# A change to a kernel

A Trainium2 kernel in Tile. Each change is traced through the code before it is run; then its result is given, and at the end why.

## The inputs

From the reference program:

~~~python
D_MODEL = 1024
BATCH = 1
SEQ = 1024
DEPTH = 1
GRID_W = 64
CTX_LEN = 256
GLA_HEADS = 4
GLA_DK = 64
GLA_DV = 128
GLA_WIDTH = GLA_HEADS * GLA_DV
GATE_RANK = 16
GATE_NORMALIZER = 16.0
CHUNK = 64
POOL_WINDOWS = (2, 4, 8, 16)
POOL_GROUP = 128
POOL_WIDTH = POOL_GROUP * len(POOL_WINDOWS)
MIX_WIDTH = GLA_WIDTH + POOL_WIDTH
Q_COLS = GLA_HEADS * GLA_DK
K_COLS = GLA_HEADS * GLA_DK
V_COLS = GLA_WIDTH
G_COLS = GLA_WIDTH
A_COLS = 2 * GATE_RANK
P_COLS = POOL_WIDTH
OFF_K = Q_COLS
OFF_V = OFF_K + K_COLS
OFF_G = OFF_V + V_COLS
OFF_A = OFF_G + G_COLS
OFF_P = OFF_A + A_COLS
IN_COLS = OFF_P + P_COLS
N_GROUPS = 4
EXPERTS_PER_GROUP = 8
N_EXPERTS = N_GROUPS * EXPERTS_PER_GROUP
TOP_K_INNER = 2
D_EXPERT = 256
EPS = 1e-6
kernel_name = "hybrid_gla_pool_hmoe_prefix_dit"
_drawn_inputs = setup_inputs
def setup_inputs(seed: int = 0) -> dict:
    key = jax.random.key(seed)
    ks = jax.random.split(key, 24)
    f32 = jnp.float32
    def nrm(k, shape, s):
        return jax.random.normal(k, shape, f32) * s
    D = D_MODEL
    return {
        "x": nrm(ks[0], (BATCH, SEQ, D), 1.0),
        "c": nrm(ks[1], (BATCH, D), 1.0),
        "ctx": nrm(ks[2], (BATCH, CTX_LEN, D), 1.0),
        "c_ctx": nrm(ks[3], (D,), 1.0),
        "w_ada": nrm(ks[4], (DEPTH, D, 6 * D), D ** -0.5),
        "b_ada": nrm(ks[5], (DEPTH, 6 * D), 0.02),
        "norm1_g": 1.0 + nrm(ks[6], (DEPTH, D), 0.02),
        "w_in": nrm(ks[7], (DEPTH, D, IN_COLS), D ** -0.5),
        "w_decay": nrm(ks[8], (DEPTH, 2, GATE_RANK, GLA_HEADS * GLA_DK), GATE_RANK ** -0.5),
        "b_decay": nrm(ks[9], (DEPTH, 2, GLA_HEADS * GLA_DK), 0.1),
        "gla_norm_g": 1.0 + nrm(ks[10], (DEPTH, GLA_DV), 0.02),
        "w_pool": nrm(ks[11], (DEPTH, len(POOL_WINDOWS), POOL_GROUP, POOL_GROUP), POOL_GROUP ** -0.5),
        "pool_scale": 1.0 + nrm(ks[12], (DEPTH, POOL_WIDTH), 0.02),
        "w_out": nrm(ks[13], (DEPTH, MIX_WIDTH, D), MIX_WIDTH ** -0.5),
        "norm2_g": 1.0 + nrm(ks[14], (DEPTH, D), 0.02),
        "w_router_group": nrm(ks[15], (DEPTH, D, N_GROUPS), D ** -0.5),
        "w_router_expert": nrm(ks[16], (DEPTH, D, N_EXPERTS), D ** -0.5),
        "w_expert_in": nrm(ks[17], (DEPTH, N_EXPERTS, D, 2 * D_EXPERT), D ** -0.5),
        "w_expert_out": nrm(ks[18], (DEPTH, N_EXPERTS, D_EXPERT, D), D_EXPERT ** -0.5),
        "final_norm_g": 1.0 + nrm(ks[19], (D,), 0.02),
    }
def setup_inputs(seed=0):
    import zlib
    import numpy as np
    out = dict(_drawn_inputs(seed))
    spreads = {}
    factors = {}
    for name, (base, spread) in spreads.items():
        noise = np.random.default_rng([zlib.crc32(name.encode()), seed]).standard_normal(out[name].shape)
        drawn = base * np.exp(spread * noise) if base else spread * noise
        out[name] = __import__('jax').numpy.asarray(drawn.astype(out[name].dtype))
    for name, factor in factors.items():
        out[name] = (out[name] * factor).astype(out[name].dtype)
    return out
~~~

## The kernel

This version passes the check below. Parts that the changes do not touch are left out, as marked.

~~~python
import itertools
from contextlib import ExitStack
import concourse.bass as bass
import concourse.tile as tile
from concourse import mybir
from concourse.bass import ds
from concourse._compat import with_exitstack
F32 = mybir.dt.float32
F32R = mybir.dt.float32r
BF = mybir.dt.bfloat16
I32 = mybir.dt.int32
U32 = mybir.dt.uint32
AF = mybir.ActivationFunctionType
OP = mybir.AluOpType
AX = mybir.AxisListType
PSUM = bass.MemoryType.PSUM
DRAM = bass.MemoryType.DRAM
P = 128
D = 1024
NT = 8
NCT = 2
H = 4
E = 32
EPS = 1e-6
# ... lines 25 to 40 stand in the diff
BIG = 1.0e6
O_ID, O_MF, O_MB, O_CF, O_CB, O_DM, O_LE = (128 * j for j in range(7))
O_IND = 896
O_S2 = 898
O_TRI = 900
O_IO = 1028
O_I8 = 1156
O_TOK = 1164
O_RK = 1165
O_CP = O_RK + E
O_X = O_CP + E
O_TH = O_X + NX
O_TL = O_TH + NT
N_CST = O_TL + 1
def constants():
    import numpy as np
    s = np.arange(P)[:, None]
    t = np.arange(P)[None, :]
    c = np.zeros((P, N_CST), np.float32)
    half = P // 2
    c[:, O_ID:O_ID + P] = s == t
    c[:, O_MF:O_MF + P] = ((s <= t).astype(np.float32) - (s < half)) / 16.0
    c[:, O_MB:O_MB + P] = ((s >= t).astype(np.float32) - (s >= half)) / 16.0
    c[:, O_CF:O_CF + P] = (s > t) / 16.0
    c[:, O_CB:O_CB + P] = (s < t) / 16.0
    c[:, O_DM:O_DM + P] = 1.0 + (s == t)
    c[:, O_LE:O_LE + P] = s <= t
    c[:, O_IO:O_IO + P] = t
    c[:, O_TRI:O_TRI + P] = s < t
    c[:half, O_IND] = 1.0 / 16.0
    c[half:, O_IND + 1] = 1.0 / 16.0
    for j in range(4):
        c[32 * j, O_S2] = 1.0
        c[32 * j + 1, O_S2 + 1] = 1.0
    c[:, O_I8:O_I8 + 8] = np.arange(8)[None, :] - 1000.0
    c[:, O_TOK] = np.arange(P) + 1.0
    c[:, O_RK:O_RK + E] = PLACES
    c[:, O_CP:O_CP + E] = [CAPS[r] for r in PLACES]
    c[:, O_X:O_X + NX] = np.arange(NX)[None, :]
    c[:, O_TH:O_TH + NT] = 4 * np.arange(NT)[None, :] + s // 32
    c[:, O_TL] = np.arange(P) % 32
    inv = np.zeros((4, 16, 64), np.float32)
    for g, w in enumerate((2, 4, 8, 16)):
        lo = w // 2
        hi = w - 1 - lo
        cnt = []
        for n in (16, 64):
            i = np.arange(n)
            cnt.append(np.clip(i + hi + 1, 0, n) - np.clip(i - lo, 0, n))
        inv[g] = 1.0 / (cnt[0][:, None] * cnt[1][None, :]).astype(np.float32)
    return c, inv.reshape(4, 1024)
def row_bcast(ap_row, n, parts=P):
    return bass.AP(tensor=ap_row.tensor, offset=ap_row.offset, ap=[[0, parts], [1, n]])
@with_exitstack
def hybrid_layer(ctx, tc, x, c, ctx_in, c_ctx, w_ada, b_ada, norm1_g, w_in, w_decay, b_decay, gla_norm_g,
                 w_pool, pool_scale, w_out, norm2_g, w_rg, w_re, w_e_in, w_e_out, final_g, cst_d, inv_d, out):
    nc = tc.nc
    ve, sc, gp, te, sy = nc.vector, nc.scalar, nc.gpsimd, nc.tensor, nc.sync
    x = x[0]
    ctx_in = ctx_in[0]
    w_ada = w_ada[0]
    b_ada = b_ada[0]
    w_in = w_in[0]
    w_out = w_out[0]
    w_e_in = w_e_in[0]
    w_e_out = w_e_out[0]
    out = out[0]
    const = ctx.enter_context(tc.tile_pool(name="const", bufs=1))
    dram = ctx.enter_context(tc.tile_pool(name="scratch", bufs=1, space=DRAM))
    kvb_d = [dram.tile([P, 1280], F32, name=f"kvb_d{i}") for i in range(NT)]
    g_d = [dram.tile([P, 512], F32, name=f"g_d{i}") for i in range(NT)]
    mod_d = dram.tile([4096], F32, name="mod_d")
    h2_d = dram.tile([D, D], F32, name="h2_d")
    x2_d = dram.tile([D, D], F32, name="x2_d")
    tab_d = dram.tile([P, NX, 4], I32, name="tab_d")
    ident = const.tile([P, P], F32, name="ident")
# ... lines 117 to 126 left out
    rowp = phr.enter_context(tc.tile_pool(name="rowp", bufs=1, side="right"))
# ... lines 128 to 147 left out
    def split(hi, lo, src, en=ve):
        sc.activation(hi, src, AF.Copy)
        en.tensor_tensor(lo, src, hi.bitcast(F32), OP.subtract)
    ps = ctx.enter_context(tc.tile_pool(name="ps", bufs=1, space=PSUM))
    turn = {}
    def bank(*banks):
        turn[banks] = (turn.get(banks, -1) + 1) % len(banks)
        b = banks[turn[banks]]
        return ps.tile([P, 512], F32, name=f"bank{b}", tag=f"bank{b}")
# ... lines 157 to 160 left out
    def spread(dst, vec, k0):
        for j in range(4):
            te.matmul(dst[:, j * P:(j + 1) * P], lhsT=ident[0:8, k0 + j:k0 + j + 1].to_broadcast([8, P]), rhs=vec,
# ... lines 164 to 173 left out
    def load_split(pool, cols, tag, kper=2, w=w_in, bufs=4):
        n = sum(b - a for a, b in cols)
        his, los = [], []
        def step(kk):
# ... lines 178 to 184 left out
            hi = pool.tile([P, kper, n], F32R, name=tag + "h", tag=tag + "h", bufs=bufs)
            lo = pool.tile([P, kper, n], F32R, name=tag + "l", tag=tag + "l", bufs=bufs)
            split(hi, lo, raw)
            for j in range(kper):
                his.append(hi[:, j])
                los.append(lo[:, j])
# ... lines 191 to 203 left out
    def ada_row(b, g, k):
# ... lines 205 to 210 left out
        wt = rowp.tile([P, D], F32, name="wat", bufs=3)
        sy.dma_start(wt, w_ada[k * P:(k + 1) * P, D * g:D * (g + 1)])
        for j in range(4):
            te.matmul(acc[32 * j:32 * j + 32, 0:256], lhsT=cT[:, k, :], rhs=wt[:, 256 * j:256 * (j + 1)],
# ... lines 215 to 218 left out
    with tc.tile_pool(name="pp", bufs=2) as pp, \
# ... lines 220 to 234 left out
        def x_T(i, tags):
            xs = xts[i]
            for b in range(2):
                pt = bank(tags[(2 * i + b) % len(tags)])
                for j in range(4):
                    k = 4 * b + j
                    te.transpose(pt[:, j * P:(j + 1) * P], xs[:, k * P:(k + 1) * P], ident)
# ... lines 242 to 247 left out
        def ada_load(kp):
# ... lines 249 to 251 left out
            for kk in range(2):
                for s in range(2):
# ... lines 254 to 258 left out
                    wa[kp].append(t)
# ... lines 260 to 279 left out
        def wp_split(kp):
            hi = pp.tile([P, 2, 512], F32R, name="wph", bufs=4)
            lo = pp.tile([P, 2, 512], F32R, name="wpl", bufs=4)
            split(hi, lo, wraw[kp])
            for j in range(2):
                wph[2 * kp + j] = hi[:, j]
                wpl[2 * kp + j] = lo[:, j]
        def affine(en, k, lo, hi, t):
            en.tensor_scalar(hall[:, k, lo:hi], hall[:, k, lo:hi], Acol[:, t, k:k + 1], Scol[:, t, k:k + 1],
# ... lines 289 to 297 left out
        def pool_mm(acc, half, k, gs):
            hh, hl = ph_[half, k]
            for g in gs:
                cs = slice(g * P, (g + 1) * P)
                te.matmul(acc[g], lhsT=wph[k][:, cs], rhs=hh, start=(k == 0), stop=False)
                te.matmul(acc[g], lhsT=wpl[k][:, cs], rhs=hh, start=False, stop=False)
            for g in gs:
                cs = slice(g * P, (g + 1) * P)
# ... lines 306 to 314 left out
        sy.dma_start(ident, cst_d[:, 0:P])
# ... lines 316 to 327 left out
        te.transpose(pc[:, 0:16], cc, ident[:16, :16])
        te.transpose(pc[:, 16:44], vec, ident[:28, :28])
        ve.tensor_copy(cT[:, :, 0:2], pc[:, 0:16].rearrange("p (t k) -> p k t", t=2))
        ve.tensor_copy(vcol, pc[:, 16:44])
        ve.tensor_scalar(sccol, sccol, 1.0, None, op0=OP.add)
# ... lines 333 to 431 left out
    def pool_group(g):
        w = (2, 4, 8, 16)[g]
        lo = w // 2
# ... lines 435 to 440 left out
        gp.memset(cur[:, :, 0:lo], 0.0)
        gp.memset(cur[:, :, lo + 64:], 0.0)
        gp.tensor_copy(cur[:, :, lo:lo + 64], src.rearrange("p (r c) -> p r c", c=64))
        bufs = [b, a]
        d = 1
        while d < w:
# ... lines 447 to 451 left out
            else:
                nr = 16 + w
                r = bufs[0][:, 0:nr * 64].rearrange("p (r c) -> p r c", c=64)
                gp.memset(r[:, 0:lo], 0.0)
                gp.memset(r[:, lo + 16:], 0.0)
                gp.tensor_tensor(r[:, lo:lo + 16], cur[:, :, 0:64], cur[:, :, d:d + 64], OP.add)
# ... lines 458 to 515 left out
    def state_step(lo, n, i, prev, last):
        q = slice(lo, lo + 64)
# ... lines 518 to 525 left out
    with tc.tile_pool(name="kv", bufs=2) as kv:
# ... lines 527 to 537 left out
        def decay_in(n):
# ... lines 539 to 544 left out
            te.transpose(pa[0:33, 0:P], aext, ident)
# ... lines 546 to 652 left out
    iota, i8, tok0, places, caps, xnum, tokh, tokl = (csl[:, o - O_IO:o - O_IO + n] for o, n in
                                          ((O_IO, P), (O_I8, 8), (O_TOK, 1), (O_RK, E), (O_CP, E), (O_X, NX), (O_TH, NT), (O_TL, 1)))
# ... lines 655 to 657 left out
    def logit_part(src):
        pt = bank(6, 4, 5)
        for j in range(4):
            te.transpose(pt[:, j * P:(j + 1) * P], src[:, j * P:(j + 1) * P], ident)
# ... lines 662 to 667 left out
    def out_proj(i, w):
# ... lines 669 to 672 left out
        (gp if i and w is not wo else ve).tensor_tensor(hl, src, hh.bitcast(F32), OP.subtract)
        return bank(2) if w is wo else bank(0, 2), (hh, hl)
    with tc.tile_pool(name="qp", bufs=2) as qp:
# ... lines 676 to 685 left out
        def router_cols():
            pt = bank(6, 4, 5)
            te.transpose(pt[:, 0:24], rows, ident[:24, :24])
# ... lines 689 to 715 left out
        def qk_T(i):
# ... lines 717 to 719 left out
            for dst, src in ((s["q"], s["qb"]), (s["k"], s["kb"])):
                pt = bank(6, 4, 5)
                for h in range(H):
                    te.transpose(pt[:, h * P:(h + 1) * P], src[:, h * P:(h + 1) * P], ident)
                if src is s["qb"]:
                    sc.activation(dst, pt, AF.Copy)
                else:
                    ve.tensor_copy(dst, pt)
        def scores(i):
            s = at[i]
            pf, pbk = bank(0), bank(1)
            for d, dst in ((1, pbk), (0, pf)):
                for h in range(H):
                    te.matmul(dst[:, h * P:(h + 1) * P], lhsT=s["k"][64 * d:64 * d + 64, h * P:(h + 1) * P],
                              rhs=s["q"][64 * d:64 * d + 64, h * P:(h + 1) * P], start=True, stop=True)
            am = s["a"] = qp.tile([P, H, P], F32, name="am", bufs=1)
            sc.activation(am.rearrange("p h t -> p (h t)"), pbk, AF.Copy)
            ve.copy_predicated(am, mle[:, None, :].to_broadcast([P, H, P]), pf.rearrange("p (h t) -> p h t", h=H))
            (ve if i < 2 else gp).tensor_tensor(am, am, dmask[:, None, :].to_broadcast([P, H, P]), OP.mult)
        def mix_heads(i):
            s = at[i]
            po = bank(7)
            for h in range(H):
                hsl = slice(h * P, (h + 1) * P)
                te.matmul(po[:, hsl], lhsT=s["q"][:, hsl], rhs=dS[:, i, h], start=True, stop=False)
                te.matmul(po[:, hsl], lhsT=s["a"][:, h], rhs=s["v"][h], start=False, stop=True)
            og = s["o"] = qp.tile([P, H, P], F32, name="og", bufs=1)
            sc.activation(og.rearrange("p h t -> p (h t)"), po, AF.Square)
            ss = qp.tile([P, H], F32, name="oss")
            ve.tensor_reduce(ss, og, AX.X, OP.add)
            rms_rstd(ss, ss, H, float(P))
            ve.tensor_tensor(og, po.rearrange("p (h t) -> p h t", h=H), ss[:, :, None].to_broadcast([P, H, P]), OP.mult)
            (ve if i < 2 else gp).tensor_tensor(og, og, s["g"].rearrange("p (h t) -> p h t", h=H), OP.mult)
        def mix_out(i):
            pt = bank(6, 4, 5)
            for h in range(H):
                te.transpose(pt[:, h * P:(h + 1) * P], at[i]["o"][:, h], ident)
            sc.activation(mix[:, i, 0:4], pt.rearrange("p (h t) -> p h t", h=H), AF.Copy)
        def out0(i):
            ts_ = slice(i * P, (i + 1) * P)
            xr = qp.tile([P, 512], F32, name="xr")
            sy.dma_start(xr, x[ts_, 0:512])
            po, hs = out_proj(i, wo)
            tokproj(po, hs, wo)
            x2 = at[i]["x2"] = qp.tile([P, 512], F32, name="x2h")
            ve.tensor_tensor(x2, po, gta[:, 0:512], OP.mult)
            ve.tensor_tensor(x2, x2, xr, OP.add)
            sy.dma_start(x2_d[ts_, 0:512], x2)
            sc.activation(xr, x2, AF.Square, accum_out=ss0[:, i:i + 1])
        def logit0(i):
            pt = logit_part(at[i]["x2"])
            xT = qp.tile([P, 4, P], F32, name="xT")
            sc.activation(xT, pt.rearrange("p (j t) -> p j t", j=4), AF.Copy)
            at[i]["xT"] = xT
        def logit0_mm(i):
            sc.activation(lga[:, i], logit_mm(0, at[i]["xT"]), AF.Copy)
        with tc.manual_schedule(engines={mybir.EngineType.PE}):
            qk_rows(0)
            router_cols()
            for half in range(2):
                pool_mix(half)
            router_bias()
            stages = ((mix_out, 3), (mix_heads, 2), (scores, 1), (qk_T, 0), (logit0_mm, 6), (logit0, 5), (out0, 4))
            for n in range(NT + 6):
                if n + 1 < NT:
                    qk_rows(n + 1)
                if n < 4:
                    wo_steps[n]()
                if n == 3:
                    sc.dma_start(gta, row_bcast(mod_d[0:D], D))
                if n == 6:
                    sc.dma_start(shm, row_bcast(mod_d[D:2 * D], D))
                    sc.dma_start(scm, row_bcast(mod_d[2 * D:3 * D], D))
                    for b in range(2):
                        ns = slice(b * 512, (b + 1) * 512)
                        n2b = qp.tile([P, 512], F32, name="xr")
                        sc.dma_start(n2b, row_bcast(norm2_g[0, ns], 512))
                        ve.scalar_tensor_tensor(scm[:, ns], scm[:, ns], 1.0, n2b, op0=OP.add, op1=OP.mult)
                for stage, lag in stages:
                    if 0 <= n - lag < NT:
                        stage(n - lag)
    phs.close()
# ... lines 802 to 808 stand in the diff
    nxm = late.tile([P, 1], I32, name="nxm")
    one = late
    w1p = ctx.enter_context(tc.tile_pool(name="w1p", bufs=1, side="right"))
    ohall = one.tile([P, NT, 2, E], F32, name="ohall")
    ohb = one.tile([P, NT, E], BF, name="ohb")
    wgt = one.tile([P, NT, 2], F32, name="wgt")
    posall = one.tile([P, NT, 2], F32, name="posall")
    tok = one.tile([P, NT], F32, name="tok")
    rst = one.tile([P, NT], F32, name="rst")
    for i in range(NT):
        gp.tensor_scalar(tok[:, i:i + 1], tok0, i * P - 1 - BIG, None, op0=OP.add)
    ph2 = ExitStack()
    op = ph2.enter_context(tc.tile_pool(name="op", bufs=2))
    rt = ph2.enter_context(tc.tile_pool(name="rt", bufs=1))
    x2b = [op.tile([P, D], F32, name=f"x2b{j}", bufs=1) for j in range(3)]
    h2b = [op.tile([P, D], F32, name=f"h2b{j}", bufs=1) for j in range(2)]
    xTb = [op.tile([P, 4, P], F32, name=f"xTb{j}", bufs=1) for j in range(2)]
    tsum = bank(7)[:, 0:6 * E]
    iota_b = one.tile([P, P], BF, name="iota_b")
    gp.tensor_copy(iota_b, iota)
    tot = one.tile([P, E], BF, name="tot")
    def first(t, val, top, n):
        for i in range(val.shape[1]):
            ve.scalar_tensor_tensor(t[:, i], val[:, i], top[:, i], i8[:, 0:n], op0=OP.is_ge, op1=OP.mult)
    def route(a, b):
        m = b - a
        rs = slice(a, b)
        def tl(name, *shape):
            return rt.tile([P, m, *shape], F32, name=name, tag=name)
        lg = lga[:, rs]
        gm = tl("gm", 1)
        ve.tensor_reduce(gm[:, :, 0], lg[:, :, 0:4], AX.X, OP.max)
        G = tl("G", 4)
        first(G, lg[:, :, 0:4], gm, 4)
        mn = tl("mn", 2)
        ve.tensor_reduce(mn[:, :, 0], G, AX.X, OP.min)
        ve.tensor_tensor(G, i8[:, None, 0:4].to_broadcast([P, m, 4]), mn[:, :, 0:1].to_broadcast([P, m, 4]), OP.is_equal)
        gsel = tl("gsel", 4, 8)
        ve.tensor_tensor(gsel, lg[:, :, 4:36].rearrange("p i (g e) -> p i g e", g=4),
                         G[:, :, :, None].to_broadcast([P, m, 4, 8]), OP.mult)
        s8 = tl("s8", 8)
        ve.tensor_reduce(s8, gsel.rearrange("p i g e -> p i e g"), AX.X, OP.add)
        top = tl("top", 8)
        for i in range(m):
            ve.max(top[:, i], s8[:, i])
        yield
        O = tl("O", 2, 8)
        for ch in range(2):
            first(O[:, :, ch], s8, top[:, :, ch:ch + 1], 8)
        ve.tensor_reduce(mn[:, :, 0], O[:, :, 0], AX.X, OP.min)
        for i in range(m):
            ve.scalar_tensor_tensor(O[:, i, 1], O[:, i, 1], mn[:, i, 0:1], O[:, i, 1], op0=OP.not_equal, op1=OP.mult)
        ve.tensor_reduce(mn[:, :, 1], O[:, :, 1], AX.X, OP.min)
        yield
        for ch in range(2):
            ve.tensor_tensor(O[:, :, ch], i8[:, None, :].to_broadcast([P, m, 8]),
                             mn[:, :, ch:ch + 1].to_broadcast([P, m, 8]), OP.is_equal)
        for ch in range(2):
            ve.tensor_tensor(ohall[:, rs, ch].rearrange("p i (g e) -> p i g e", g=4),
                             G[:, :, :, None].to_broadcast([P, m, 4, 8]),
                             O[:, :, ch][:, :, None, :].to_broadcast([P, m, 4, 8]), OP.mult)
        ve.tensor_tensor(ohb[:, rs], ohall[:, rs, 0], ohall[:, rs, 1], OP.add)
        yield
        eg = tl("eg", 4)
        ve.tensor_tensor(eg, lg[:, :, 0:4], gm.to_broadcast([P, m, 4]), OP.subtract)
        e2 = tl("e2", 1)
        ve.tensor_tensor(e2, top[:, :, 1:2], top[:, :, 0:1], OP.subtract)
        sc.activation(eg, eg, AF.Exp)
        sc.activation(e2, e2, AF.Exp)
        den = tl("den", 1)
        ve.tensor_reduce(den[:, :, 0], eg, AX.X, OP.add)
        ve.scalar_tensor_tensor(den, e2, 1.0, den, op0=OP.add, op1=OP.mult)
        ve.reciprocal(wgt[:, rs, 0:1], den)
        ve.tensor_tensor(wgt[:, rs, 1:2], wgt[:, rs, 0:1], e2, OP.mult)
    def total(a):
# ... lines 884 to 897 left out
    def place(a, b, pc):
        m = b - a
        rs = slice(a, b)
# ... lines 901 to 915 left out
    def weights(a, b, V):
        rest = rt.tile([P, b - a, 2], F32, name="rest", tag="rest")
        part = rt.tile([P, b - a, 2, 3], BF, name="part", tag="part")
        gp.tensor_copy(part[:, :, :, 0], wgt[:, a:b])
        gp.tensor_tensor(rest, wgt[:, a:b], part[:, :, :, 0], OP.subtract)
        gp.tensor_copy(part[:, :, :, 1], rest)
        gp.tensor_tensor(rest, rest, part[:, :, :, 1], OP.subtract)
        gp.tensor_copy(part[:, :, :, 2], rest)
        for k in range(3):
            gp.tensor_tensor(V[:, :, :, 3 + k], ohall[:, a:b],
                             part[:, :, :, k:k + 1].to_broadcast([P, b - a, 2, E]), OP.mult)
    def finish_idx(ix, tokens):
        ve.tensor_scalar(ix, tokens, BIG, None, op0=OP.add)
# ... lines 929 to 956 left out
    def out1_in(i):
        ts_ = slice(i * P, (i + 1) * P)
# ... lines 959 to 983 left out
        pt = logit_part(x2b[i % 3][:, 512:])
# ... lines 985 to 988 left out
    with tc.manual_schedule(engines={mybir.EngineType.PE, mybir.EngineType.DVE}):
# ... lines 990 to 1024 left out
        i = NT - 1
        next(rB)
        logit1(i)
        pcum = counts(3, 5)
        SB = place(3, 5, pcum)
        total(5)
        next(rB, None)
        VB = values(3, 5)
        weights(3, 5, VB)
        out1_h2(i)
        logit1_mm(i)
        next(rC)
        tables(tsum, VB, SB, 0, 6, start=False)
        tab = rt.tile([P, 6, E], F32, name="tab_ab")
        sc.activation(tab, tsum.rearrange("p (a e) -> p a e", e=E), AF.Copy)
        next(rC)
        next(rC)
        pcum = counts(5, 8)
        VC = values(5, 8)
        t1, t2 = (rt.tile([P, NS], F32, name=f"tab_{j}") for j in range(2))
        ve.scalar_tensor_tensor(t1, tab[:, 0, ND:], 32.0, tab[:, 1, ND:], op0=OP.mult, op1=OP.add)
        ve.scalar_tensor_tensor(t2, tab[:, 2, ND:], -BIG, t1, op0=OP.mult, op1=OP.add)
        SC = place(5, 8, pcum)
        pd = bank(0, 2)[:, 0:3 * NS]
        tables(pd, VC, SC, 0, 3, e0=ND)
        ve.scalar_tensor_tensor(t2, pd[:, 2 * NS:], -BIG, t2, op0=OP.mult, op1=OP.add)
        ve.scalar_tensor_tensor(t2, pd[:, 0:NS], 32.0, t2, op0=OP.mult, op1=OP.add)
        ve.scalar_tensor_tensor(idx[:, 0:NS], pd[:, NS:2 * NS], BIG, t2, op0=OP.add, op1=OP.add)
        pf = bank(0, 2)
        tfin = one.tile([P, 2, E], F32, name="tfin")
        tables(pf[:, 0:3 * E], VC, SC, 0, 3)
        ve.tensor_tensor(tab[:, 0:3], tab[:, 0:3], pf[:, 0:3 * E].rearrange("p (a e) -> p a e", e=E), OP.add)
        ve.scalar_tensor_tensor(tfin[:, 0], tab[:, 0], 32.0, tab[:, 1], op0=OP.mult, op1=OP.add)
        ve.scalar_tensor_tensor(tfin[:, 0], tab[:, 2], -BIG, tfin[:, 0], op0=OP.mult, op1=OP.add)
        cnt = one.tile([P, E], F32, name="cnt")
        ve.tensor_copy(cnt, pcum[:, 3])
        next(rC, None)
        weights(5, 8, VC)
        pf = bank(7)
        tables(pf[:, 0:3 * E], VC, SC, 3, 6)
        ve.tensor_tensor(tab[:, 3:], tab[:, 3:], pf[:, 0:3 * E].rearrange("p (a e) -> p a e", e=E), OP.add)
        ve.tensor_tensor(tfin[:, 1], tab[:, 4], tab[:, 5], OP.add)
        ve.tensor_tensor(tfin[:, 1], tfin[:, 1], tab[:, 3], OP.add)
    ph2.close()
    ph3 = ExitStack()
    mo = ph3.enter_context(tc.tile_pool(name="mo", bufs=2))
    slabs += [slab(wop, tag, 4) for tag in ("woh", "wol") for j in range(4)]
    gtm = mo.tile([P, D], F32, name="gtm", bufs=1)
    gm8 = row_vec(late, "gm8", mod_d[3 * D:4 * D])
    fg8 = row_vec(late, "fg8", final_g)
    xbufs = hslab[0:NXB]
    slabs += [slab(mo, f"wz{j}") for j in range(N_W2)]
    ecol = iota[:, 0:E]
    rank = one.tile([E, 1], F32, name="rank")
    M = one.tile([E, E], F32, name="M")
    eid = one.tile([1, E], I32, name="eid")
    def expert_order():
        key = one.tile([E, E], F32, name="key")
        t = one.tile([E, E], F32, name="key_t")
        col = one.tile([E, 1], F32, name="key_c")
        ve.scalar_tensor_tensor(key, cnt[0:E], float(E), ecol[0:E], op0=OP.mult, op1=OP.add)
        ve.tensor_scalar(key[:, ND:], ecol[0:E, ND:], -float(E), None, op0=OP.add)
        ve.tensor_tensor(t, key, ident[0:E, 0:E], OP.mult)
        ve.tensor_reduce(col, t, AX.X, OP.add)
        ve.tensor_scalar(t, key, col, None, op0=OP.is_lt)
        ve.tensor_reduce(rank, t, AX.X, OP.add)
        ve.tensor_scalar(M, places[0:E], rank, None, op0=OP.is_equal)
    def order_tables():
        pe = bank(0, 2, 1)
        te.matmul(pe[0:1, 0:E], lhsT=tok0[0:E], rhs=M, start=True, stop=True)
        ve.tensor_scalar(eid, pe[0:1, 0:E], -1.0, None, op0=OP.add)
        pt = bank(7)
        for a in range(2):
            te.transpose(pt[0:E, a * P:(a + 1) * P], tfin[:, a], ident)
        tT = mo.tile([E, 2, P], F32, name="tT", bufs=1)
# ... lines 1100 to 1114 stand in the diff
            if j % 4 == 0:
                yield
            ve.scalar_tensor_tensor(dst, src, float(P * j), dst, op0=OP.is_gt, op1=OP.add)
    def extra_blocks():
        ones_e = one.tile([E, P], F32, name="ones_e")
        gp.memset(ones_e, 1.0)
        zer = one.tile([P, E], F32, name="zer")
        gp.memset(zer, 0.0)
        dg = one.tile([E, 3, E], F32, name="dg")
        cap = one.tile([E, 1], F32, name="cap")
        ve.tensor_tensor(dg[:, 0], M, caps[0:E], OP.mult)
        ve.tensor_reduce(cap, dg[:, 0], AX.X, OP.add)
        yield
        ve.tensor_scalar(dg[:, 0], ident[0:E, 0:E], cap, None, op0=OP.mult)
        ve.tensor_scalar(dg[:, 1], ident[0:E, 0:E], rank, None, op0=OP.mult)
        pt = bank(7)
        te.matmul(pt[:, 0:2 * E], lhsT=ones_e, rhs=dg[:, 0:2].rearrange("p a e -> p (a e)"), start=True, stop=True)
        yield
        er = one.tile([P, 3, E], F32, name="er")
        ve.tensor_copy(er[:, 0:2], pt[:, 0:2 * E].rearrange("p (a e) -> p a e", a=2))
        over = one.tile([P, E], F32, name="over")
        nx = one.tile([P, E], F32, name="nx")
        incl = over
        ve.tensor_tensor(over, cnt, er[:, 0], OP.subtract)
        yield from excess(nx, over)
        yield
        ve.tensor_tensor_scan(incl, nx, zer, 0.0, op0=OP.add, op1=OP.add)
        ve.tensor_tensor(er[:, 2], incl, nx, OP.subtract)
        ve.tensor_scalar(incl, incl, float(NDB), None, op0=OP.add)
        ve.tensor_copy(nxm, incl[:, E - 1:E])
        yield
        ve.tensor_tensor(dg[:, 0], incl[0:E], ident[0:E, 0:E], OP.mult)
        ve.tensor_reduce(cap, dg[:, 0], AX.X, OP.add)
        yield
        ve.tensor_scalar(dg[:, 0, 0:NX], xnum[0:E], cap, None, op0=OP.is_ge)
        pt = bank(7)
        te.matmul(pt[:, 0:NX], lhsT=ones_e, rhs=dg[:, 0, 0:NX], start=True, stop=True)
        obt = mo.tile([P, NT * 2, E], F32, name="obt", bufs=1)
        oh = ohall.rearrange("p i c e -> p (i c) e")
        pr = one.tile([P, 3, NT * 2], F32, name="pr")
        for n in range(3):
            ve.tensor_tensor(obt, oh, er[:, n][:, None, :].to_broadcast([P, NT * 2, E]), OP.mult)
            yield
            if n == 0:
                ve.tensor_scalar(eid_x, pt[:, 0:NX], float(E - 1), None, op0=OP.min)
            ve.tensor_reduce(pr[:, n], obt, AX.X, OP.add)
        pcap, prk, poff = (pr[:, n] for n in range(3))
        pf_ = posall.rearrange("p i c -> p (i c)")
        q, tm, fl, slot, sec = (one.tile([P, NT * 2], F32, name=f"xq{j}") for j in range(5))
        xb = q
        ve.tensor_tensor(q, pf_, pcap, OP.subtract)
        ve.tensor_scalar(tm, q, 1.0, None, op0=OP.add)
        yield from excess(fl, tm)
        yield
        ve.tensor_scalar(tm, fl, 0.5, None, op0=OP.is_lt)
        ve.scalar_tensor_tensor(sec, pf_, P - 0.5, tm, op0=OP.is_gt, op1=OP.mult)
        ve.tensor_scalar(tm, fl, 0.5, None, op0=OP.is_gt)
        yield
        ve.tensor_tensor(poff, poff, fl, OP.add)
        ve.scalar_tensor_tensor(poff, poff, float(NDB - 1 + 100), tm, op0=OP.add, op1=OP.mult)
        yield
        ve.tensor_scalar(fl, fl, float(-P), float(P), op0=OP.mult, op1=OP.add)
        ve.tensor_tensor(q, q, fl, OP.add)
        ve.tensor_tensor(q, q, tm, OP.mult)
        ve.scalar_tensor_tensor(slot, pf_, float(-P), sec, op0=OP.add, op1=OP.mult)
        ve.tensor_tensor(slot, slot, q, OP.add)
        ve.scalar_tensor_tensor(prk, prk, float(100 - (E - NDB)), sec, op0=OP.add, op1=OP.mult)
        ve.scalar_tensor_tensor(xb, poff, -100.0, prk, op0=OP.add, op1=OP.add)
        yield
        px = bank(7)
        for i in range(0, NT, 2):
            ox = mo.tile([P, 4, NX], F32, name="ox", bufs=1)
            ve.tensor_tensor(ox, xnum[:, None, :].to_broadcast([P, 4, NX]),
                             xb[:, 2 * i:2 * i + 4, None].to_broadcast([P, 4, NX]), OP.is_equal)
            V = mo.tile([P, 4, 2, NX], F32, name="Vx", bufs=1)
            ve.tensor_tensor(V[:, :, 1], ox, wgt[:, i:i + 2].rearrange("p i c -> p (i c)")[:, :, None]
                             .to_broadcast([P, 4, NX]), OP.mult)
            for j in range(2):
                ve.tensor_scalar(V[:, 2 * j:2 * j + 2, 0], ox[:, 2 * j:2 * j + 2], tok[:, i + j:i + j + 1], None,
                                 op0=OP.mult)
            yield
            for j in range(4):
                n = 2 * i + j
                S = mo.tile([P, P], F32, name="Sx")
                ve.tensor_scalar(S, iota, slot[:, n:n + 1], None, op0=OP.is_equal)
                te.matmul(px[:, 0:2 * NX], lhsT=S, rhs=V[:, j].rearrange("p a e -> p (a e)"), start=(n == 0),
                          stop=(n == NT * 2 - 1))
                if j % 2:
                    yield
        tfx = mo.tile([P, 2 * NX], F32, name="tfx", bufs=1)
# ... lines 1205 to 1210 stand in the diff
        ve.tensor_copy(tab[:, :, 2].bitcast(F32), wtab_x)
        ve.tensor_copy(tab[:, :, 3], eid_x)
        sy.dma_start(tab_d, tab)
    nblk = [0]
    class Block:
        def __init__(self, parts, wt):
            self.parts = [(ev, pre, bass.IndirectOffsetOnAxis(ap=ix[0:hi - lo].bitcast(U32), axis=0), slice(lo, hi))
                          for ev, pre, ix, lo, hi in parts]
            self.m = m = parts[-1][4]
            self.wt = wt[0:m]
        def gather(self):
            self.xg = xbufs[nblk[0] % NXB][0:self.m]
            nblk[0] += 1
            for ev, pre, ix, q in self.parts:
                gp.indirect_dma_start(out=self.xg[q], out_offset=None, in_=h2_d, in_offset=ix, bounds_check=D - 1,
                                      oob_is_err=False)
        def weights(self, j):
            for ev, pre, ix, q in self.parts:
                if j not in pre:
                    if callable(ev):
                        if "e" not in pre:
# ... lines 1232 to 1237 stand in the diff
            self.xT = wst.tile([P, 8, P], F32, name="hh", bufs=2)[:, :, 0:m]
            for b in range(2):
                pt = bank(6, 4)[:, 0:4 * m]
                for j in range(4):
                    k = 4 * b + j
                    te.transpose(pt[:, j * m:(j + 1) * m], self.xg[:, k * P:(k + 1) * P], ident[0:m, 0:m])
                pt = pt.rearrange("p (j t) -> p j t", j=4)
                if b:
                    ve.tensor_copy(self.xT[:, 4:8], pt)
                else:
                    sc.activation(self.xT[:, 0:4], pt, AF.Copy)
        def w1(self, kk):
            if kk == 0:
                self.ph = bank(5, 3)
            ws = list(self.weights(kk))
            for j in range(2):
                k = 2 * kk + j
                for w, q in ws:
                    te.matmul(self.ph[q], lhsT=self.xT[:, k, q], rhs=w[:, j * 512:(j + 1) * 512], start=(k == 0),
                              stop=(k == 7))
        def gate(self):
            m = self.m
            ga = self.ga = mo.tile([P, 256], F32, name="ga")[0:m]
            sc.activation(ga, self.ph[0:m, 0:256], AF.Silu)
            ve.tensor_tensor(ga, ga, self.ph[0:m, 256:512], OP.mult)
        def gate_T(self):
            m = self.m
            pt = bank(6, 4)[:, 0:2 * m]
            for j in range(2):
                te.transpose(pt[:, j * m:(j + 1) * m], self.ga[:, j * P:(j + 1) * P], ident[0:m, 0:m])
            self.gT = mo.tile([P, 2, P], F32, name="gT")[:, :, 0:m]
            sc.activation(self.gT, pt.rearrange("p (j t) -> p j t", j=2), AF.Copy)
        def products2(self):
            m = self.m
            py = [bank(0, 2, 1) for n in range(2)]
            for j in range(2):
                ws = list(self.weights(4 + j))
                for n in range(2):
                    for w, q in ws:
                        te.matmul(py[n][q], lhsT=self.gT[:, j, q], rhs=w[:, n * 512:(n + 1) * 512], start=(j == 0),
                                  stop=(j == 1))
            y = mo.tile([P, D], F32, name="y")[0:m]
            for n in range(2):
                ns = slice(n * 512, (n + 1) * 512)
                ve.scalar_tensor_tensor(y[:, ns], py[n][0:m], self.wt, gtm[0:m, ns], op0=OP.mult, op1=OP.mult)
            return y
        def w2(self):
            y = self.products2()
            for ev, pre, ix, q in self.parts:
                gp.indirect_dma_start(out=x2_d, out_offset=ix, in_=y[q], in_offset=None, bounds_check=D - 1,
                                      oob_is_err=False, compute_op=OP.add)
        def gather_x2(self):
            (ev, pre, ix, q), = self.parts
            self.x2 = next_slab()[0:self.m]
            gp.indirect_dma_start(out=self.x2, out_offset=None, in_=x2_d, in_offset=ix, bounds_check=D - 1,
                                  oob_is_err=False)
        def w2_sum(self):
            y = self.y = self.products2()
            (ev, pre, ix, q), = self.parts
            ve.tensor_tensor(y, y, self.x2, OP.add)
        def w2_out(self):
            (ev, pre, ix, q), = self.parts
            y = self.y
            final_norm(self.x2, y, self.x2)
            gp.indirect_dma_start(out=out, out_offset=ix, in_=self.x2, in_offset=None, bounds_check=D - 1,
                                  oob_is_err=False)
            gp.indirect_dma_start(out=x2_d, out_offset=ix, in_=y, in_offset=None, bounds_check=D - 1, oob_is_err=False)
    def final_norm(dst, src, junk):
        m = src.shape[0]
        ss = mo.tile([P, 1], F32, name="ss3")[0:m]
        sc.activation(junk, src, AF.Square, accum_out=ss)
        ve.tensor_scalar(ss, ss, 1.0 / D, EPS, op0=OP.mult, op1=OP.add)
        gp.tensor_tensor(ss, ss, mhalf[0:m, 0:1], OP.pow)
        ve.scalar_tensor_tensor(dst, src, ss, fgb[0:m], op0=OP.mult, op1=OP.mult)
    def part(c, lo):
# ... lines 1313 to 1343 stand in the diff
    def rows():
        next(row_order).rows()
        gather()
    with tc.manual_schedule(engines={mybir.EngineType.PE}):
        for _ in range(NXB):
            gather()
        expert_order()
        next(row_order).rows()
        for n in range(-1, len(units) - 1):
            u, v, w = (units[n + k] if 0 <= n + k < len(units) else [] for k in range(3))
            for kk in range(2):
                for b in v:
                    b.w1(kk)
            for b in u:
                b.gate_T()
            if n < 0:
                order_tables()
                gather()
                for h in range(2):
                    pt = bank(0, 2, 1)
                    spread(pt, gm8, 4 * h)
                    sc.activation(gtm[:, h * 512:(h + 1) * 512], pt, AF.Copy)
            final = n == len(units) - 2
            if final:
                for b in u:
                    b.w2()
                last, = v
                for j in range(2, 6):
                    list(last.weights(j))
                last.gather_x2()
                fgb = next_slab()
                for h in range(2):
                    pt = bank(0, 2, 1)
                    spread(pt, fg8, 4 * h)
                    sc.activation(fgb[:, h * 512:(h + 1) * 512], pt, AF.Copy)
                y1 = [next_slab() for i in range(NT)]
                jk = next_slab()
                for i in range(NT):
                    sy.dma_start(y1[i], x2_d[i * P:(i + 1) * P])
            for b in v:
                b.w1(2)
            if n >= 1:
                next(extra, None)
            todo = len(w)
            if todo and len(v) == 1:
                rows()
                todo -= 1
            for b in v:
                b.w1(3)
                if todo:
                    rows()
                    todo -= 1
            for b in v:
                b.gate()
            if n >= 1:
                next(extra, None)
            if final:
                for b in v:
                    b.gate_T()
                    b.w2_sum()
                for i in range(NT):
                    final_norm(y1[i], y1[i], jk)
                    sy.dma_start(out[i * P:(i + 1) * P], y1[i])
                last.w2_out()
                break
            for b in u:
                b.w2()
            if n >= 1:
                next(extra, None)
    nxv = nc.values_load(nxm[0:1, 0:1], min_val=NDB, max_val=NX)
    with tc.For_i(NDB, nxv) as n:
        row = mo.tile([P, 4], I32, name="row")
        sy.dma_start(row, tab_d[:, ds(n, 1), :].rearrange("p a f -> p (a f)"))
        ev = sy.value_load(row[0:1, 1:2], min_val=0, max_val=E - 1)
        b = Block([(ev, {}, row[:, 0:1], 0, P)], row[:, 2:3].bitcast(F32))
# ... lines 1419 to 1435 left out
def kernel(**inputs):
# ... lines 1437 to 1445 left out
    for name, a in named:
        arrays[f"in_{name}_dram"] = a
        args.append(nc.dram_tensor(f"in_{name}_dram", a.shape, _mybir.dt.from_np(a.dtype), kind="ExternalInput").ap())
    for i, (shape, dtype) in enumerate(_OUTS):
        dt = _mybir.dt.from_np(_np.dtype(dtype))
        args.append(nc.dram_tensor(f"out_{i}_dram", shape, dt, kind="ExternalOutput").ap())
# ... lines 1452 to 1455 left out
~~~

## The check

Each version is built for the chip and then run in the instruction-level simulator with its race detector on. The run must end, and the outputs must be finite and agree with the reference within bounds. A version can fail by a data race, a semaphore race, a deadlock, NaN or inf, wrong values, a read of memory that it has not written, or a refusal by the build. The simulator fills memory that was never written with NaN and refuses most reads of bytes that still belong to an earlier tile. Tile gives a tile its slot at its first write; tiles of one tag take their slots in the order in which the code first writes them, while other ready work may be reordered; a deadlock over slots is found when the kernel is built.

## Change 1, to the kernel above

~~~diff
--- before.py
+++ after.py
@@ -25,16 +25,21 @@
 NX = 28
 NS = 6
 ND = E - NS
-NP = NS // 2
-N3 = 2
-NQ = N3 + 4
-NU = NP + NQ + ND - 2 * NQ - N3
-CAPS = [64] * NS + [32] * 5 + [48] * 3 + [64] * 6 + [80] * 2 + [96] * 3 + [128] * 5 + [256] * 2
+NP, NA, NQ, NG = NS // 2, 4, 5, 5
+C_X = NS
+C_A = C_X + NA
+C_B = C_A + NA
+C_C = C_B + NQ
+C_S = C_C + NQ
+C_D = C_S + NG
+C_Y = C_D + 2
+U_A, U_C, U_S, U_D = NP, NP + NA, NP + NA + NQ, NP + NA + NQ + NG
+U_Y = U_D + 2
+CAPS = [64] * NS + [32] * 5 + [48] * 5 + [64] * 5 + [80] + [96] * 3 + [112] * 2 + [128] * 3 + [P + 32, P + 64]
+PLACES = [*range(NS), *range(NS, NS + 4), *range(NS + 15, NS + 19), *range(NS + 5, NS + 10),
+          *range(NS + 14, NS + 9, -1), *range(NS + 19, E), NS + 4]
+ORDER = [0, 1, 2, 13, 3, 14, 7, 15, 4, 8, 17, 18, 16, 5, 9, 6, 10, 11, 12]
 NDB = 2
-C_B, C_A, C_1 = NS + N3, NS + N3 + NQ, NS + N3 + 2 * NQ
-PLACES = [*range(NS), *range(NS + 1, NS + 2 * N3, 2), *range(NS, NS + 2 * N3, 2), *range(NS + 2 * N3, C_A),
-          *range(C_1 - 1, C_A - 1, -1), *range(C_1, E)]
-ORDER = [*range(NP), 10, 11, 5, 13, 6, 19, 14, 7, 15, 20, 8, 3, 4, 16, 17, 18, 12, 9]
 N_W1 = 8
 N_W2 = 3
 NXB = 3
@@ -802,7 +807,7 @@
     phe.close()
     late = ctx.enter_context(tc.tile_pool(name="late", bufs=1, side="right"))
     idx = late.tile([P, E], I32, name="idx")
-    wtab = late.tile([P, NU], F32, name="wtab")
+    wtab = late.tile([P, U_Y + 1], F32, name="wtab")
     idx_x = late.tile([P, NX], I32, name="idx_x")
     wtab_x = late.tile([P, NX], F32, name="wtab_x")
     eid_x = late.tile([P, NX], I32, name="eid_x")
@@ -1100,15 +1105,14 @@
         ve.tensor_copy(tT, pt[0:E, 0:2 * P].rearrange("p (a n) -> p a n", a=2))
         pt = bank(0, 2, 1)
         te.matmul(pt[:, 0:ND], lhsT=tT[:, 0], rhs=M[:, NS:], start=True, stop=True)
-        w = pt[:, ND:ND + NU]
-        te.matmul(w[0:64, 0:NP], lhsT=tT[:, 1, 0:64], rhs=M[:, 0:NP], start=True, stop=True)
-        te.matmul(w[64:P, 0:NP], lhsT=tT[:, 1, 0:64], rhs=M[:, NP:NS], start=True, stop=True)
-        te.matmul(w[0:64, NP:], lhsT=tT[:, 1, 0:64], rhs=M[:, C_A:], start=True, stop=True)
-        te.matmul(w[64:P, NP:NP + NQ], lhsT=tT[:, 1, 0:64], rhs=M[:, C_B:C_A], start=True, stop=True)
-        te.matmul(w[96:P, NP:NP + N3], lhsT=tT[:, 1, 0:32], rhs=M[:, NS:C_B], start=True, stop=True)
-        te.matmul(w[64:P, NP + NQ:], lhsT=tT[:, 1, 64:P], rhs=M[:, C_1:], start=True, stop=True)
+        w = pt[:, ND:ND + U_Y + 1]
+        for lo, hi, u, c, n in ((0, 64, 0, 0, NP), (64, P, 0, NP, NP), (0, 96, U_A, C_A, NA), (96, P, U_A, C_X, NA),
+                                (0, 64, U_C, C_C, NQ), (64, P, U_C, C_B, NQ), (0, P, U_S, C_S, NG + 2),
+                                (96, P, U_Y, C_Y, 1)):
+            te.matmul(w[lo:hi, u:u + n], lhsT=tT[:, 1, 0:hi - lo], rhs=M[:, c:c + n], start=True, stop=True)
         finish_idx(idx[:, NS:], pt[:, 0:ND])
-        ve.tensor_copy(wtab, w)
+        ve.tensor_copy(wtab[:, 0:U_Y], w[:, 0:U_Y])
+        ve.tensor_copy(wtab[96:P, U_Y:], w[96:P, U_Y:])
     def excess(dst, src):
         ve.tensor_scalar(dst, src, 0.0, None, op0=OP.is_gt)
         for j in range(1, 8):
@@ -1205,6 +1209,10 @@
         ve.tensor_copy(tfx, px[:, 0:2 * NX])
         finish_idx(idx_x, tfx[:, 0:NX])
         ve.tensor_copy(wtab_x, tfx[:, NX:])
+        pt = bank(7)
+        te.matmul(pt[64:96, 0:1], lhsT=ident[:, 0:32], rhs=tfx[:, NX:NX + 1], start=True, stop=True)
+        ve.tensor_copy(wtab[64:96, U_Y:], pt[64:96, 0:1])
+        ve.tensor_copy(wtab[0:64, U_Y:], tfx[0:64, NX + 1:NX + 2])
         tab = one.tile([P, NX, 4], I32, name="tab")
         ve.tensor_copy(tab[:, :, 0], idx_x)
         ve.tensor_copy(tab[:, :, 1], eid_x)
@@ -1232,6 +1240,9 @@
                             pre["e"] = ev()
                         ev = pre["e"]
                     pre[j] = expert_slab(ev, j)
+                if len(self.parts) > 1 and q.stop - q.start > 64:
+                    yield pre[j], slice(q.start, q.start + 64)
+                    q = slice(q.start + 64, q.stop)
                 yield pre[j], q
         def rows(self):
             m = self.m
@@ -1313,31 +1324,28 @@
         ev = ND + c if c < NS else lambda: sy.value_load(eid[0:1, c:c + 1], min_val=0, max_val=E - 1)
         return ev, {}, idx[:, c:c + 1], lo, lo + min(CAPS[PLACES[c]], P)
     extra = extra_blocks()
-    units = []
-    second = set()
-    for u in ORDER:
-        wt = wtab[:, u:u + 1]
-        if u < NP + NQ:
-            k = u - NP
-            parts = [part(u, 0), part(u + NP, 64)] if k < 0 else [part(C_A + k, 0), part(C_B + k, 64)]
-            if 0 <= k < N3:
-                parts.append(part(NS + k, 96))
-            units.append([Block(parts, wt)])
-            continue
-        c = C_1 + u - NP - NQ
-        p = part(c, 0)
-        units.append([Block([p], wt)])
-        if CAPS[PLACES[c]] > P:
-            s = PLACES[c] - (E - NDB)
-            b = Block([(*p[0:2], idx_x[:, s:s + 1], 0, CAPS[PLACES[c]] - P)], wtab_x[:, s:s + 1])
-            units[-1].append(b)
-            second.add(b)
+    top = [part(C_D + j, 0) for j in range(2)]
+    merged = Block([(*top[1][0:2], idx_x[:, 1:2], 0, 64), (*top[0][0:2], idx_x[:, 0:1], 64, 96), part(C_Y, 96)],
+                   wtab[:, U_Y:])
+    def unit(u):
+        if u < U_A:
+            parts = [part(u, 0), part(u + NP, 64)]
+        elif u < U_C:
+            parts = [part(C_A + u - U_A, 0), part(C_X + u - U_A, 96)]
+        elif u < U_S:
+            parts = [part(C_C + u - U_C, 0), part(C_B + u - U_C, 64)]
+        elif u < U_D:
+            parts = [part(C_S + u - U_S, 0)]
+        else:
+            parts = [top[u - U_D]]
+        return [Block(parts, wtab[:, u:u + 1])] + [merged] * (u == U_D + 1)
+    units = [unit(u) for u in ORDER]
     blocks = [b for u in units for b in u]
     row_order, gather_order = iter(blocks), iter(blocks)
     def gather():
         b = next(gather_order, None)
         if b:
-            if b in second:
+            if b is merged:
                 for _ in extra:
                     pass
             b.gather()
~~~

### Trace

1. The diff, hunk by hunk.
   - Constants: new NP, NA, NQ, NG, the column offsets C_*, the unit offsets U_*, and new `CAPS`, `PLACES` and `ORDER`.
   - `wtab` becomes [P, U_Y + 1].
   - `order_tables`: eight matmuls into a PSUM tile from `bank(0, 2, 1)`, then two copies into `wtab`.
   - `extra_blocks`: one matmul into `bank(7)` rows 64:96, plus copies into `wtab[64:96, U_Y:]` and `wtab[0:64, U_Y:]`.
   - `Block.weights`: a part wider than 64 rows, in a block of several parts, is yielded as two slices.
   - Units: C_A is paired with C_X at row 96 and C_C with C_B at row 64. One `merged` block of three parts replaces the two second blocks, and `gather` drains `extra` for it.

2. Constants by number. NS=6, ND=26, NP=3, NA=4, NQ=5, NG=5. C_X=6, C_A=10, C_B=14, C_C=19, C_S=24, C_D=29, C_Y=31. U_A=3, U_C=7, U_S=12, U_D=17, U_Y=19. `ORDER` has 19 entries, each of 0..18 once, and ends in 12. `CAPS` by rank: 0-5 are 64; 6-10 are 32; 11-15 are 48; 16-20 are 64; 21 is 80; 22-24 are 96; 25-26 are 112; 27-29 are 128; 30 is 160; 31 is 192. That is 32 entries. `PLACES` by column: 0-5; columns 6-9 hold ranks 6-9; columns 10-13 hold ranks 21-24; columns 14-18 hold 11-15; columns 19-23 hold 20 down to 16; columns 24-30 hold 25-31; column 31 holds 10. That is 32 distinct ranks.

3. `order_tables`. Does `ve.tensor_copy(wtab[:, 0:U_Y], w[:, 0:U_Y])` read only written PSUM? Columns 0:3 are written on rows 0:64 and 64:128. Columns 3:7 are written on 0:96 and 96:128. Columns 7:12 are written on 0:64 and 64:128, and 12:19 on 0:128. All are covered. Column 19 has only rows 96:128, and only those are copied. The tile uses 26 + 20 = 46 columns, inside the bank. The groups start and stop at once, so clearing bits over a quadrant harms no open group. Closed.

4. Column U_Y of `wtab`. Rows 96:128 come from `order_tables`. Rows 64:96 come from the matmul with `lhsT=ident[:, 0:32]`, which puts tfx[i, NX] on row 64+i. Rows 0:64 come from `tfx[0:64, NX + 1:NX + 2]`. The merged parts are top[1] with `idx_x[:, 1:2]` on 0:64, top[0] with `idx_x[:, 0:1]` on 64:96, and C_Y on 96:128. Columns 29 and 30 hold ranks 30 and 31, whose excess over P is 32 and 64, so widths and weights match. VectorE reading PSUM and writing SBUF is legal. `if b is merged` drains `extra` before the gather, which puts the writers first. Closed.

5. Lifetime of weight slabs. `merged` shares the `pre` dictionaries of top[0] and top[1], and top[0] belongs to the preceding unit 17. How many slabs are handed out between the load of top[0]'s slab 3 and its use in merged? Unit 8's w2 takes four (two experts), top[1] takes four and C_Y four: twelve, so thirteen live slabs are needed. The ring length is in lines left out. The final phase gives a lower bound: `list(last.weights(j))` holds four slabs while `gather_x2`, `fgb`, eight `y1` and `jk` take eleven more, and the four are used afterwards. In the passing version that needs at least fourteen, since `jk` is written only after the four are read. Thirteen fits. Closed.

6. The final unit. `last, = v` and `(ev, pre, ix, q), = self.parts` need one block with one part. Unit 12 is part(24, 0), with rank 25 and cap 112. `final_norm` works on m=112 rows. Closed.

7. Row coverage of blocks with several parts. `self.m = m = parts[-1][4]`, while each part covers only its own slice. Does every block cover 0:m?
   - Units 0-2: 0:64 and 64:128. Covered.
   - Units 7-11: C_C ranks 20..16 give 0:64, and C_B ranks 11..15 give 64:112, m=112. Covered.
   - Units 4-6: columns 11-13, ranks 22-24, cap 96, give 0:96, then 96:128. Covered.
   - Unit 3: column 10, rank 21, cap 80, gives 0:80. Column 6 at row 96 gives 96:128, so m=128. Rows 80:96 belong to no part.

8. Was such a gap there before? In the old constants, C_A columns 14-19 held ranks 19..14, all of cap 64, and C_B began at 64. Its first two entries held ranks 6 and 8 (32 rows, to 96), followed by the third part at 96; the others ended at 96 or 112, which was m. No old block had a hole. The gap is new with cap 80.

9. Follow unit 3, the fifth in `ORDER`, block number 4. Gather: `self.xg = xbufs[4 % 3]`, the buffer of block 1, all of whose rows 0:128 were named by its gathers. Rows 80:96 are stale but belong to the same buffer, and the transposes with the copies after them fill all of `self.xT[:, :, 0:128]`. No fault here.

10. w1: `self.ph = bank(5, 3)` makes a new tile. The yields are (slab, 0:64), (slab, 64:80) and (slab of C_X, 96:128). The middle matmul has 16 stationary columns and so writes 16 partitions. The Trainium skill's PSUM page says that the inactive partitions of a written quadrant get their bit set and keep their data. So partitions 80:96 of the new `ph` hold whatever the bank's earlier tile left.

11. gate: `sc.activation(ga, self.ph[0:m, 0:256], AF.Silu)` with m=128 reads partitions 80:96 of `ph`, and so does the multiplication over `self.ph[0:m, 256:512]`. Could any other write fill them? `rows`, `w1` and `weights` are the only code between `bank(5, 3)` and `gate`, and none names 80:96 of it. These bytes still belong to the previous tile of that tag, the case in which the simulator refuses a read. `products2` repeats it: `py[n][q]` is written for the same slices, and `py[n][0:m]` is read over 0:128.

12. Would the result matter numerically? Only `y[q]` is scattered, so rows 80:96 never reach x2_d, and stale finite data would leave the outputs right. The fault is the read itself, and it does not depend on routing data or schedule, since the slices are build-time constants.

13. The slice split in `weights`. The two slices 0:64 and 64:96 (or 64:80) lie in different quadrants, so `start=(k == 0)` of one does not clear the other's bits. In merged, no slice exceeds 64. Closed.

14. Weighing. The slab lifetime, the merged weights and the `wtab` columns close. What remains is unit 3's hole: cap 80 followed by a part at row 96. The ScalarE read of `ph[0:128]` meets 16 partitions that no matmul of this tile wrote. It is met on every schedule, at that block's `gate`, before its `products2`. The forecast is a refused read of another tile's data; a pass remains possible only if the simulator counts the whole quadrant as written.

Verdict before the run: it reads memory that it has not written, or goes out of bounds (chance of passing: 14 in 100).

### Result

The version read memory that it had not written, or went out of bounds.

~~~text
RuntimeError: Attempt to read data for psum tensor bank5_4966 (id: 270) accessed memory that's potentially conflicting with
  - bank5_4771 (line 161, id: 257)
~~~

## Trying a fix

Steps 7 to 11 found it: the refused tile `bank5_4966` fits unit 3's `ph`, and `bank5_4771` the bank's earlier tile, whose rows 80:96 remain. `CAPS` rank 21 must end at row 96, where its partner starts; a partner at row 80 would miss the 32-row boundary.

~~~diff
--- before.py
+++ after.py
@@ -36,5 +36,5 @@
 U_A, U_C, U_S, U_D = NP, NP + NA, NP + NA + NQ, NP + NA + NQ + NG
 U_Y = U_D + 2
-CAPS = [64] * NS + [32] * 5 + [48] * 5 + [64] * 5 + [80] + [96] * 3 + [112] * 2 + [128] * 3 + [P + 32, P + 64]
+CAPS = [64] * NS + [32] * 5 + [48] * 5 + [64] * 5 + [96] * 4 + [112] * 2 + [128] * 3 + [P + 32, P + 64]
 PLACES = [*range(NS), *range(NS, NS + 4), *range(NS + 15, NS + 19), *range(NS + 5, NS + 10),
           *range(NS + 14, NS + 9, -1), *range(NS + 19, E), NS + 4]
~~~

Rank 21 now covers 0:96, split into 0:64 and 64:96, so unit 3 writes all 128 rows of `ph` and `py`. The list keeps 32 entries; `caps` feeds the same 96 to the overflow arithmetic, and `order_tables` already writes weights on 0:96. No tile grows. The remaining risk is a later fault in `merged` or its weight column that the refused read hid; the printed code shows none. Chance of passing: 85 in 100.

The patched version passed the check.

The pass confirms that the missing rows of unit 3 were the fault, and the version with the new weight column builds, runs and gives outputs that agree with the reference; the patched version was not run on a chip. The patch cures the fault, because real matmuls now write every row that is read. It gives up the 80-row cap for rank 21. The cap did not have to end at row 96: the code could instead widen only the matmul slice in `Block.weights`.

## Why change 1 failed

The rule that decides the case comes from the check: the simulator refuses most reads that touch bytes that still belong to an earlier tile. Before the change the packed blocks left no gap below their `m`, so the whole-height reads in `gate` and `products2` met only written rows.

On a chip, rows 80:96 would carry an older block's values. Later matmuls skip those columns and no scatter names those rows, so the outputs would likely be unaffected (not run).

The trace in hindsight. The forecast was right; steps 7, 10 and 11 decided it. Step 11's list of the code between `bank(5, 3)` and `gate` is too short: the loop also runs `gate_T` of the preceding unit and `next(extra, None)` there. Their PSUM writes go to banks 6, 4 and 7, so the step's conclusion stands. Recounted: 32 caps, 32 distinct ranks, 19 units, 46 PSUM columns, thirteen slabs needed against at least fourteen, and unit 3 as block number 4.

Step 5 rests on the slab ring, whose code is left out; the pass of the patched version agrees with it. The failure settles step 14's doubt: the checker does not count the quadrant's unwritten rows as written. The pass also supports steps 3 and 4, whose lines the patch leaves unchanged, and step 13, where 64:80 becomes 64:96. Whether block 4 draws bank 5 or bank 3 depends on earlier turns; the message fits bank 5.

To carry over. When row capacities or part offsets of a packed block change, list each block's slices and check that their union covers every row up to the `m` that later instructions read, not only that the slices do not overlap.
